# A change to a kernel

A Trainium2 kernel in raw Bass. Each change is traced through the code before it is run; then its result is given, and at the end why.

## The inputs

From the reference program:

~~~python
D_MODEL = 1024
BATCH = 1
SEQ = 256
DEPTH = 2
HEAD_DIM = 64
ROPE_THETA = 10000.0
RET_HEADS = 4
RET_DK = 64
RET_DV = 64
RET_CHUNK = 128
SWA_Q_HEADS = 6
SWA_KV_HEADS = 2
SWA_WINDOW = 128
SWA_BLOCK = 128
MLA_HEADS = 6
MLA_Q_RANK = 384
MLA_KV_RANK = 256
MLA_NOPE = 64
MLA_ROPE = 32
MLA_V = 64
MLA_BLOCK = 128
RET_W = RET_HEADS * RET_DV
SWA_W = SWA_Q_HEADS * HEAD_DIM
MLA_W = MLA_HEADS * MLA_V
D_MIX = RET_W + SWA_W + MLA_W
IN_SIZES = (
    RET_HEADS * RET_DK,
    RET_HEADS * RET_DK,
    RET_W,
    RET_W,
    SWA_Q_HEADS * HEAD_DIM,
    SWA_KV_HEADS * HEAD_DIM,
    SWA_KV_HEADS * HEAD_DIM,
    MLA_Q_RANK,
    MLA_KV_RANK,
    MLA_ROPE,
)
IN_COLS = sum(IN_SIZES)
N_EXPERTS = 16
N_GROUPS = 4
EXPERTS_PER_GROUP = N_EXPERTS // N_GROUPS
TOP_K = 2
D_EXPERT = 256
DEEPNORM_ALPHA = (2 * DEPTH) ** 0.25
DEEPNORM_BETA = (8 * DEPTH) ** -0.25
LN_EPS = 1e-5
RMS_EPS = 1e-6
NEG_INF = -1e30
DEPTH_2 = 1
N_ATTN_HEADS = 8
ATTN_WIDTH = N_ATTN_HEADS * HEAD_DIM
def setup_inputs(seed=0):
    out = dict(first_inputs(seed))
    for name, value in second_inputs(seed + 1).items():
        if name != "x":
            out[name + "_2"] = value
    return out
def setup_inputs(seed=0):
    import zlib
    import numpy as np
    out = dict(_drawn_inputs(seed))
    spreads = {}
    factors = {'ret_gn_w': 8.0,
     'swa_sinks': 8.0,
     'mla_q_norm_w': 5.343,
     'mla_kv_norm_w': 5.265,
     'norm1_g_2': 4.31,
     'conv_b_2': 6.33,
     'b_rg_2': 38.221,
     'b_ig_2': 32.626,
     'q_norm_g_2': 8.0,
     'k_norm_g_2': 8.0,
     'norm2_g_2': 9.439}
    for name, (base, spread) in spreads.items():
        noise = np.random.default_rng([zlib.crc32(name.encode()), seed]).standard_normal(out[name].shape)
        drawn = base * np.exp(spread * noise) if base else spread * noise
        out[name] = __import__('jax').numpy.asarray(drawn.astype(out[name].dtype))
    for name, factor in factors.items():
        out[name] = (out[name] * factor).astype(out[name].dtype)
    return out
~~~

## The kernel

This version passes the check below. Parts that the changes do not touch are left out, as marked.

~~~python
from contextlib import ExitStack
import numpy as np
import concourse.bass as bass
from concourse import mybir
P = 128
SEQ, D, NL = 256, 1024, 2
T = SEQ // P
KD = D // P
HD = 64
RET_H, SWA_H, SWA_KV, MLA_H = 4, 6, 2, 6
Q_RANK, KV_RANK, NOPE, ROPE_D, MLA_VD = 384, 256, 64, 32, 64
DQ = NOPE + ROPE_D
N_EXP, N_GRP, D_EXP = 16, 4, 256
# ... lines 14 to 18 left out
C_MLA = (RET_H + SWA_H) * HD // P
# ... lines 20 to 23 left out
C_RQ, C_RV, C_SQ, C_SK, C_SV, C_CQ, C_KR = 0, 512, 1024, 1408, 1536, 1664, 2304
N_LAT = Q_RANK + KV_RANK + ROPE_D
N_SWA = C_CQ - C_SQ
F32 = mybir.dt.float32
F32R = mybir.dt.float32r
ALU = mybir.AluOpType
ACT = mybir.ActivationFunctionType
AX = mybir.AxisListType
# ... lines 32 to 39 stand in the diff
    ("mla_k0", 4), ("mla_k1", 5), ("mla_k2", 6), ("mla_v0", 7), ("mla_v1", 0),
    ("mla_q_swap0", 2), ("mla_q_swap1", 1), ("mla_q_swap2", 3), ("mla_kr_swap", 4),
    ("ret_s0", 5), ("ret_s1", 6), ("ret_s2", 7), ("ret_s3", 0), ("ret_o", 4),
# ... lines 43 to 53 left out
FINAL_JOBS = [
# ... lines 55 to 62 left out
    ("sfx4", 4), ("sfx5", 5), ("sfx6", 4), ("sfx7", 5),
    ("att0", 6), ("att1", 7), ("out2", 2), ("out3", 3),
    ("n2T0", 0), ("n2T1", 1), ("n2T2", 2), ("n2T3", 3),
# ... lines 66 to 71 stand in the diff
            "ff0": N_CHUNK // 2, "ff1": N_CHUNK // 2}
def place_jobs(jobs):
    count, where = [0] * 8, {}
    for name, bank in jobs:
# ... lines 76 to 78 left out
def tables():
# ... lines 80 to 100 left out
    low = (i // HD == j // HD).astype(np.float64)
# ... lines 102 to 121 left out
    def __init__(self, eng, sem, start=0):
        self.eng, self.sem, self.start, self.n = eng, sem, start, 0
# ... lines 124 to 127 left out
def build(nc, a, out):
    ctx = ExitStack()
    with ctx:
        def sb(name, shape):
            return ctx.enter_context(nc.sbuf_tensor(name, shape, F32))
        def sem(name):
            return ctx.enter_context(nc.semaphore(name))
# ... lines 135 to 138 left out
        def over(name, where, word, shape):
            return nc.alloc_sbuf_tensor_at(name, shape, F32R, offset=place[where] + 4 * word)
        tab = sb("tab", [P, TABLE_W])
        X = sb("X", [P, T, D])
        XT = region("XT", [P, KD, SEQ])
        LNB = sb("LNB", [P, 2, D])
        WA = region("WA", [P, 9472])
        WE = region("WE", [P, 12480])
        WB = region("WB", [P, KD * D])
        AC = region("AC", [P, 10240])
        small = sb("small", [P, 1400])
        UNIT = 2048
        W_LAT_END = KD * N_LAT
        E_SLOT = 6240
        WH = [over("WH0", "AC", 0, [P, UNIT]), over("WH1", "AC", 2 * UNIT, [P, UNIT]), over("WH2", "AC", 4 * UNIT, [P, UNIT]),
              over("WH3", "WB", 0, [P, UNIT])]
        WL = [over("WL0", "AC", UNIT, [P, UNIT]), over("WL1", "AC", 3 * UNIT, [P, UNIT]), over("WL2", "WA", W_LAT_END, [P, UNIT]),
              over("WL3", "WB", UNIT, [P, UNIT])]
        XTH = over("XTH", "WA", W_LAT_END + UNIT, [P, KD, SEQ])
        XTL = over("XTL", "WB", 3 * UNIT, [P, KD, SEQ])
# ... lines 159 to 164 stand in the diff
        WH_dn, WL_dn = ([w[:, :].rearrange("p (c n) -> p c n", c=2) for w in part] for part in (WH, WL))
        def tb(name):
            o, w = TABLE_AT[name]
            return tab[:, o:o + w]
        class Arena:
            def __init__(self, tensor, at=0):
                self.t, self.at, self.size = tensor, at, tensor[:, :].shape[1]
            def take(self, *shape):
                w = int(np.prod(shape))
                v = self.t[:, self.at:self.at + w]
                self.at += w
                assert self.at <= self.size, (self.at, self.size)
                if len(shape) == 2:
                    v = v.rearrange("p (a b) -> p a b", b=shape[1])
# ... lines 179 to 189 stand in the diff
            w_gu.append(ar.take(KD, 2 * D_EXP))
            w_dn.append(ar.take(D_EXP // P, D))
        w_gate, w_up = ([w[:, :, n * D_EXP:(n + 1) * D_EXP] for w in w_gu] for n in range(2))
        w_out = Arena(WB).take(KD, D)
        ar = Arena(WA)
        mla_p1, mla_p0, mla_pT = ar.take(MLA_H, SEQ), ar.take(MLA_H, P), ar.take(MLA_H, 3 * P)
        swa_p1, swa_p0, swa_pT = ar.take(SWA_H, SEQ), ar.take(SWA_H, P), ar.take(SWA_H, 3 * P)
        ar = Arena(WB)
        lat_sq, lat_n, lat_rstd = ar.take(5, SEQ), ar.take(5, SEQ), ar.take(2, SEQ)
        rope_m, rope_r, kr_cos = ar.take(MLA_H, SEQ), ar.take(4, SEQ), ar.take(SEQ)
        kr_sin = ar.take(SEQ)
        ar = Arena(WB)
        gates_b = ar.take(N_EXP, SEQ)
        sig = [ar.take(512) for _ in range(2)]
        gatesT = ar.take(SEQ)
        assert ar.at <= 3 * UNIT
        ar = Arena(AC)
# ... lines 207 to 214 stand in the diff
        xl_pad = ar.take(4, SEQ + CONV - 1)
        conv_u, glT, rgT, igT, lruA = (ar.take(4, SEQ) for _ in range(5))
        lruT = Arena(AC, 3 * 1024).take(4, SEQ)
        xn = LNB[:, :, :]
        gel, lruH = LNB[:, 0, :].rearrange("p (a b) -> p a b", b=SEQ), LNB[:, 1, :].rearrange("p (a b) -> p a b", b=SEQ)
        ar = Arena(WB)
        qk_sq, qk_rstd = ar.take(4, 512), ar.take(4, 512)
        square_out = WB[:, 0:D], WA[:, 0:D]
        stS, stL, stW = (Arena(t, at).take(ST_H, 3 * P) for t, at in ((WE, 0), (WE, E_SLOT), (WA, 2 * UNIT)))
        w_bd = sb("w_bd", [P, 2, 4, P])
        ar = Arena(small)
        qn_g, kvn_g, gn_b, sink_b = ar.take(3), ar.take(2), ar.take(256), ar.take(SWA_H)
        router, rbias = ar.take(KD, N_EXP), ar.take(N_EXP)
# ... lines 228 to 256 left out
        def free(name, l, m=0):
            bank, n = count_of(name, l)
            return psum_read[bank], n + m + 1
        def full(name, l, m=0):
            bank, n = count_of(name, l)
            return psum_full[bank], n + m + 1
        def read(name, l, m=0):
            bank, n = count_of(name, l)
            return psum_read[bank], n + m + 2
        def bank(name):
            return psum[(in_layer if name in in_layer else in_final)[name][0]]
        def made(name):
            return psum_full[(in_layer if name in in_layer else in_final)[name][0]], 1
# ... lines 270 to 279 stand in the diff
        lat_squared, kr_copied = sem("lat_squared"), sem("kr_copied")
        rows_turned = sem("rows_turned")
# ... lines 282 to 291 left out
        high_made, low_made = ([sem(f"{n}_made{s}") for s in range(4)] for n in ("high", "low"))
        xt_high, xt_low = sem("xt_high"), sem("xt_low")
        hid_ready = sem("hid_ready")
        dve_moe, dve_fin, act_fin = sem("dve_moe"), sem("dve_fin"), sem("act_fin")
        proj_in = [sem(f"proj_in{s}") for s in range(2)]
        proj_high, proj_low = ([sem(f"proj_{n}{s}") for s in range(3)] for n in ("high", "low"))
# ... lines 298 to 307 left out
        def token(t):
            return slice(t * P, (t + 1) * P)
        def spread(ap, axis, shape):
            return ap.unsqueeze(axis).to_broadcast(shape)
        DVE_LINKS, POOL_LINKS, MOE_LINKS = 33, 2, 2
# ... lines 313 to 318 stand in the diff
        @block.sync
        def _(sp):
            for t in range(T):
# ... lines 322 to 339 stand in the diff
                sp.dma_start(w_out[:, C_MLA:KD, :], wo[:, C_MLA:KD, :]).then_inc(wout2_in, 16)
                def load_gate_up(e, s):
                    sp.dma_start(w_gu[s], a["exp_w_gate_up"][bass.ds(l, 1), bass.ds(e, 1)].rearrange(
                        "o e (p k) n -> p (o e k) n", k=KD)).then_inc(gu_in[s], 16)
                def load_down(e, s):
                    sp.dma_start(w_dn[s], a["exp_w_down"][bass.ds(l, 1), bass.ds(e, 1)].rearrange(
# ... lines 346 to 349 left out
                sp.wait_ge(x1_ready, (l + 1) * T)
                sp.dma_start(LNB[:, 0, :], a["ln2_g"][bass.ds(l, 1)].rearrange("o n -> (o n)").partition_broadcast(P)).then_inc(ln2_in, 16)
                sp.dma_start(LNB[:, 1, :], a["ln2_b"][bass.ds(l, 1)].rearrange("o n -> (o n)").partition_broadcast(P)).then_inc(ln2_in, 16)
                with sp.Fori(1, N_EXP // 2) as m:
                    for s in range(2):
                        sp.wait_ge(low_made[1], unit(1, l, 2 * m + (s - 2)))
                        load_gate_up(2 * m + s, s)
                        sp.wait_ge(low_made[2], unit(2, l, 2 * m + (s - 2)))
                        load_down(2 * m + s, s)
            w2 = a["w_in_2"][0].rearrange("(p k) n -> p k n", k=KD)
            for p, col in enumerate(PROJ_PAIRS):
                if p < 2:
                    sp.wait_ge(low_made[1], unit(1, NL - 1, N_EXP - 2 + p))
                else:
                    u = 2 * p - 3
                    sp.wait_ge(proj_low[u % 3], u // 3 + 1)
                sp.dma_start(w_gu[p % 2], w2[:, :, col:col + 512]).then_inc(proj_in[p % 2], 16)
            for n in ("q0", "q1", "k0", "k1"):
                sp.wait_ge(*read(n, NL))
            wo = a["w_out_2"][0].rearrange("(c p) n -> p c n", p=P)
            sp.dma_start(w_out[:, 0:6, :], wo[:, 0:6, :]).then_inc(wout_in, 16)
            sp.wait_ge(*full("v1", NL))
            sp.dma_start(w_out[:, 6:KD, :], wo[:, 6:KD, :]).then_inc(wout2_in, 16)
            sp.wait_ge(*full("att1", NL))
            def load_up(c, s):
                sp.dma_start(w_gu[s][:, :, 0:FF_CHUNK], a["w_up_2"][0].rearrange("(p k) n -> p k n", k=KD)[
                    :, :, bass.ds(c * FF_CHUNK, FF_CHUNK)]).then_inc(up_in[s], 16)
            def load_ff_down(c, s):
                sp.dma_start(w_dn[s], a["w_down_2"][0].rearrange("(g c p) n -> g p c n", c=2, p=P)[
                    bass.ds(c, 1)].rearrange("g p c n -> p (g c) n")).then_inc(down_in[s], 16)
# ... lines 380 to 382 left out
            with sp.Fori(1, N_CHUNK // 2) as m:
                for s in range(2):
                    sp.wait_ge(low_made[s], unit(s, NL, m - 1))
                    load_up(2 * m + s, s)
                    sp.wait_ge(low_made[2 + s], unit(2 + s, NL, m - 1))
                    load_ff_down(2 * m + s, s)
            o = out.rearrange("o (t p) d -> p (o t) d", p=P)
            for t in range(T):
                sp.wait_ge(*read(f"m{2 * t}", NL))
                sp.wait_ge(*read(f"m{2 * t + 1}", NL))
                sp.dma_start(o[:, t, :], X[:, t, :]).then_inc(stored, 16)
            sp.wait_ge(stored, 16 * T)
        @block.gpsimd
        def _(pool):
            with nc.allow_non_contiguous_dma(reason="small vectors"):
                pool.dma_start(router, a["router_w"].rearrange("(p k) e -> p k e", k=KD)).then_inc(router_in, 16)
                pool.dma_start(rbias, a["router_bias"].partition_broadcast(P)).then_inc(router_in, 16)
            nc.gpsimd.memset(marks[:, 8 + T:9 + T], 0.0).then_inc(k_roped, 1)
            def low_part(slot, raw, n):
                pool.wait_ge(high_made[slot], n)
# ... lines 403 to 408 stand in the diff
                    pool.dma_start(kvn_g, a["mla_kv_norm_w"][bass.ds(l, 1)].rearrange("o (c p) -> p (o c)", p=P)).then_inc(norms_in, 16)
                    pool.dma_start(gn_b, a["ret_gn_w"][bass.ds(l, 1)].rearrange("o n -> (o n)").partition_broadcast(P)).then_inc(norms_in, 16)
# ... lines 411 to 416 stand in the diff
                    pool.wait_ge(*read(name, l))
                    nc.gpsimd.tensor_tensor(rope_r[:, 2 * n:2 * n + 2, :], src, spread(tb("cos_r"), 1, [P, 2, SEQ]),
                                            ALU.mult).then_inc(ret_cos, 1)
                pool.wait_ge(norms_in, (l + 1) * 64)
                for t in range(T):
                    pool.wait_ge(*read(f"ret_vg{t}", l))
                nc.gpsimd.tensor_tensor(ret_g, ret_g, spread(gn_b, 1, [P, T, 256]), ALU.mult).then_inc(ret_gate_w, 1)
                rows = slice(NOPE, DQ)
                cos, shape = tb("cos_m")[rows], [ROPE_D, MLA_H, SEQ]
# ... lines 426 to 428 left out
                link(nc.gpsimd.tensor_tensor(mla_qT[rows], mla_qT[rows], spread(cos, 1, shape), ALU.mult))
                for n in range(3):
                    pool.wait_ge(*read(f"mla_q_swap{n}", l))
                nc.gpsimd.tensor_tensor(mla_qT[rows], mla_qT[rows], rope_m[rows], ALU.add).then_inc(q_roped, 1)
                link(nc.gpsimd.tensor_tensor(kr_cos[rows], krT[rows], cos, ALU.mult))
# ... lines 434 to 448 left out
            with nc.allow_non_contiguous_dma(reason="small vectors"):
# ... lines 450 to 463 left out
                ) + tuple((cw[:, k, :], a["conv_w_2"][0, k].rearrange("(c p) -> p c", p=P)) for k in range(CONV)):
                    pool.dma_start(dst, src).then_inc(final_in, 16)
# ... lines 466 to 488 left out
        def _(act):
# ... lines 490 to 500 left out
            def high_up(slot, raw):
                nc.scalar.copy(WH_up[slot], raw).then_inc(high_made[slot], 1)
            def high_down(slot, s, loaded, n):
                act.wait_ge(loaded[s], n * 16)
                nc.scalar.copy(WH_dn[slot], w_dn[s]).then_inc(high_made[slot], 1)
            def split_xt(prefix, l):
# ... lines 507 to 532 stand in the diff
                nc.scalar.activation(lat_rstd[:, 1, :], bank("lat_ssq")[:, SEQ:2 * SEQ], ACT.Ln, bias=tb("rms_eps"),
                                     scale=1.0 / KV_RANK).then_inc(*took("lat_ssq"))
                act.wait_ge(*read("lat_ssq", l))
# ... lines 536 to 541 stand in the diff
                for t in range(T):
# ... lines 543 to 550 stand in the diff
                softmax_exp("swa", l, swa_p1, swa_p0, 1.0)
                for t in range(T):
                    act.wait_ge(*full(f"mla_v{t}", l))
                    nc.scalar.copy(mla_v[:, t, :], bank(f"mla_v{t}")[:, 0:MLA_H * MLA_VD]).then_inc(*took(f"mla_v{t}"))
                act.wait_ge(*read("ret_o", l))
                nc.scalar.activation(ret_sq, ret_c, ACT.Square).then_inc(gn_squared, 1)
                for h in range(0, 6, 2):
                    act.wait_ge(*full(f"swa_pT{h}", l))
                    nc.scalar.copy(swa_pT[:, h, :], bank(f"swa_pT{h}")[:, 0:3 * P]).then_inc(*took(f"swa_pT{h}"))
                act.wait_ge(gn_var, l + 1)
                nc.scalar.activation(grs, gvar, ACT.Sqrt, bias=tb("ln_eps"), scale=1.0 / HD).then_inc(gn_rooted, 1)
                act.wait_ge(*full("swa_o0", l))
                nc.scalar.copy(XT[:, 2:4, :], bank("swa_o0")[:, :]).then_inc(*took("swa_o0"))
                act.wait_ge(*full("swa_o1", l))
                nc.scalar.copy(XT[:, 4, :], bank("swa_o1")[:, 0:SEQ]).then_inc(*took("swa_o1"))
                act.wait_ge(*full("ret_oT", l))
                nc.scalar.copy(XT[:, 0:2, :], bank("ret_oT")[:, :]).then_inc(*took("ret_oT"))
                softmax_exp("mla", l, mla_p1, mla_p0, DQ ** -0.5)
                for h in range(0, 6, 2):
                    act.wait_ge(*full(f"mla_pT{h}", l))
                    nc.scalar.copy(mla_pT[:, h, :], bank(f"mla_pT{h}")[:, 0:3 * P]).then_inc(*took(f"mla_pT{h}"))
                act.wait_ge(*full("mla_o0", l))
                nc.scalar.copy(XT[:, 5:7, :], bank("mla_o0")[:, :]).then_inc(*took("mla_o0"))
                act.wait_ge(*full("mla_o1", l))
                nc.scalar.copy(XT[:, 7, :], bank("mla_o1")[:, 0:SEQ]).then_inc(*took("mla_o1"))
                act.wait_ge(gu_in[0], (l * (N_EXP // 2) + 1) * 16)
# ... lines 577 to 580 left out
                for n in (0, 2):
                    act.wait_ge(*full(f"x1T{n}", l))
                    nc.scalar.copy(XT[:, 2 * n:2 * n + 2, :], bank(f"x1T{n}")[:, :]).then_inc(*took(f"x1T{n}"))
                split_xt("x1T", l)
                act.wait_ge(*full("router", l))
                nc.scalar.activation(sc, bank("router")[:, 0:2 * N_EXP], ACT.Exp, scale=-1.0).then_inc(*took("router"))
                def gates_to_dram():
                    act.wait_ge(*full("gatesT", l))
                    nc.scalar.copy(gatesT[0:N_EXP, :], bank("gatesT")[0:N_EXP, 0:SEQ]).then_inc(*took("gatesT"))
                    act.wait_ge(*read("gatesT", l))
                    act.dma_start(gates_dram[bass.ds(l, 1)].rearrange("o e t -> (o e) t"), gatesT[0:N_EXP, :]).then_inc(gates_out, 16)
# ... lines 592 to 595 left out
                def expert_step(m, s, first=False, last=False):
                    e = 2 * m + s
                    if not first:
                        act.wait_ge(hid_ready, hidden(l, e - 2))
# ... lines 600 to 621 left out
            def high_unit(u):
                if u % 2 == 0:
                    act.wait_ge(proj_in[u // 2 % 2], (u // 4 + 1) * 16)
                if u >= 3:
                    act.wait_ge(*full(PROJ_JOBS[u - 3], NL))
                nc.scalar.copy(PH[u % 3][:, :, :], (w_gate, w_up)[u % 2][u // 2 % 2]).then_inc(proj_high[u % 3], 1)
# ... lines 628 to 753 left out
        def _(pe):
            def product(dst, pairs, first=True, last=True):
                for n, (lhsT, rhs) in enumerate(pairs):
                    ins = nc.tensor.matmul(dst, lhsT, rhs, start=first and n == 0, stop=last and n == len(pairs) - 1)
                return ins
            def features(w, cols, act_T=None):
                return [(w[:, k, cols], XT[:, k, :]) for k in range(KD)]
            def rows(w, cols, t):
                return [(XT[:, k, token(t)], w[:, k, cols]) for k in range(KD)]
            def split_features(slot, cols):
                parts = []
                for k in range(KD):
                    high, low = WH_up[slot][:, k, cols], WL_up[slot][:, k, cols]
# ... lines 767 to 775 left out
            def split_down(slot, n, s, names, l, first, last):
# ... lines 777 to 779 left out
                for c in range(2):
                    high, low = HIDH[s][:, c, token(n // 2)], HIDL[s][:, c, token(n // 2)]
# ... lines 782 to 786 left out
            def transpose_rows(prefix, src, l, ready, n_ready):
                for t in range(T):
                    pe.wait_ge(ready, n_ready + (t + 1))
                    for n in range(4):
                        name = f"{prefix}{n}"
                        if t == 0:
                            pe.wait_ge(*free(name, l))
# ... lines 794 to 796 left out
                        if t == T - 1:
                            ins.then_inc(*made(name))
            def transposes_read(prefix, l):
                for n in range(4):
                    pe.wait_ge(*read(f"{prefix}{n}", l))
            def tile_of(name, n, w=SEQ):
                return bank(name)[:, n * w:(n + 1) * w]
            def probs_T(name, h, p1, p0, l):
                job = f"{name}_pT{h}"
                pe.wait_ge(*free(job, l))
# ... lines 807 to 809 left out
                nc.tensor.transpose(bank(job)[:, 2 * P:3 * P], p1[:, h, P:2 * P], ident).then_inc(*made(job))
# ... lines 811 to 816 left out
            def scores(name, kq, l):
                for n in range(3):
                    job = f"{name}_s1_{n}"
                    pe.wait_ge(*free(job, l))
                    for h in (2 * n, 2 * n + 1):
# ... lines 822 to 825 left out
                        ins = nc.tensor.matmul(tile_of(job, h % 2), qT[:, P:2 * P], kT, start=True, stop=True)
                    ins.then_inc(*made(job))
                for n, heads in enumerate((range(4), range(4, 6))):
                    job = f"{name}_s0_{n}"
                    pe.wait_ge(*free(job, l))
                    for h in heads:
# ... lines 832 to 834 left out
                            pe.wait_ge(rows_turned, l * 2 + 2)
                        ins = nc.tensor.matmul(tile_of(job, h % 4, P), qT[:, 0:P], kT[:, 0:P], start=True, stop=True)
                    ins.then_inc(*made(job))
# ... lines 838 to 882 stand in the diff
                    nc.tensor.matmul(bank(job)[:, :], tb("swap_r"), src, start=True, stop=True).then_inc(*made(job))
                scores("swa", lambda h: (swa_kT[(h // 3) * HD:(h // 3 + 1) * HD, :],
                                         swa_qT[(h // 3) * HD:(h // 3 + 1) * HD, h % 3, :]), l)
                pe.wait_ge(wup_in, (l + 1) * 32)
                for n in range(3):
                    pe.wait_ge(*free(f"mla_q{n}", l))
                    pe.wait_ge(*read("lat2", l))
                    for h in (2 * n, 2 * n + 1):
                        ins = product(tile_of(f"mla_q{n}", h % 2)[0:DQ], [
                            (w_uq[:, c, h * DQ:(h + 1) * DQ], lat_n[:, c, :]) for c in range(3)])
                    ins.then_inc(*made(f"mla_q{n}"))
                for n in range(3):
                    pe.wait_ge(*free(f"mla_k{n}", l))
                    for h in (2 * n, 2 * n + 1):
                        ins = product(tile_of(f"mla_k{n}", h % 2)[0:NOPE], [
                            (w_ukv[:, c, h * P:h * P + NOPE], lat_n[:, 3 + c, :]) for c in range(2)])
                    ins.then_inc(*made(f"mla_k{n}"))
                for t in range(T):
                    pe.wait_ge(*free(f"mla_v{t}", l))
                    product(bank(f"mla_v{t}")[:, 0:384].rearrange("p (h d) -> p h d", d=MLA_VD), [
                        (lat_n[:, 3 + c, token(t)], w_ukv[:, c, :].rearrange("p (h d) -> p h d", d=P)[:, :, NOPE:P])
                        for c in range(2)]).then_inc(*made(f"mla_v{t}"))
                turn = slice(NOPE, DQ)
                for n in range(3):
                    pe.wait_ge(*free(f"mla_q_swap{n}", l))
                    nc.tensor.matmul(bank(f"mla_q_swap{n}")[:, :], tb("swap_m")[turn, :], mla_qT[turn, 2 * n:2 * n + 2, :],
                                     start=True, stop=True).then_inc(*made(f"mla_q_swap{n}"))
                pe.wait_ge(*free("mla_kr_swap", l))
                pe.wait_ge(kr_copied, l + 1)
                nc.tensor.matmul(bank("mla_kr_swap")[:, 0:SEQ], tb("swap_m")[turn, :], krT[turn, :],
                                 start=True, stop=True).then_inc(*made("mla_kr_swap"))
                pe.wait_ge(ret_roped, (l + 1) * 2)
                for h in range(RET_H):
                    job, part = f"ret_s{h}", slice((h % 2) * HD, (h % 2 + 1) * HD)
                    pe.wait_ge(*free(job, l))
                    key_major_scores(bank(job), ret_kT[part, h // 2, :], ret_qT[part, h // 2, :]).then_inc(*made(job))
# ... lines 919 to 926 left out
                ins.then_inc(*made("ret_o"))
                def attend(name, pT, value):
                    for h in range(6):
                        job = f"{name}_o{h // 4}"
                        if h % 4 == 0:
                            pe.wait_ge(*free(job, l))
                        pe.wait_ge(*read(f"{name}_pT{h}", l))
                        dst = tile_of(job, (h // 2) % 2)[(h % 2) * HD:(h % 2 + 1) * HD, :]
                        ins = weighted_values(dst, value(h, 0), value(h, 1), pT[:, h, :])
                        if h in (3, 5):
                            ins.then_inc(*made(job))
# ... lines 938 to 976 left out
                def ready(n):
                    pe.wait_ge(xt_low, l * 4 + n + 1)
# ... lines 979 to 1013 left out
            def unit_ready(u):
                pe.wait_ge(proj_low[u % 3], u // 3 + 1)
            def project(u, ready=None):
                job = PROJ_JOBS[u]
                unit_ready(u)
                pe.wait_ge(*free(job, l))
                for c in range(2):
                    for k in range(KD):
                        if ready and c == 0 and k % 2 == 0:
                            ready(k // 2)
                        high, low = (w[u % 3][:, k, c * P:(c + 1) * P] for w in (PH, PL))
                        ins = product(tile_of(job, c), [(high, XTH[:, k, :]), (high, XTL[:, k, :]), (low, XTH[:, k, :])],
                                      k == 0, k == KD - 1)
                ins.then_inc(*made(job))
# ... lines 1028 to 1058 left out
            def z_of(h):
                job, part = f"z{h}", slice((h % 2) * HD, (h % 2 + 1) * HD)
# ... lines 1061 to 1093 left out
            for h in range(ST_H):
# ... lines 1095 to 1098 left out
                dst = tile_of(job, (h // 2) % 2)[(h % 2) * HD:(h % 2 + 1) * HD, :]
# ... lines 1100 to 1133 left out
        def _(dve):
            v = nc.vector
            def layer_norm(l, link, which, jobs, loaded, done):
                for t in range(T):
                    for half in range(2):
                        job = jobs[2 * t + half]
                        part = X[:, t, half * 512:(half + 1) * 512]
                        dve.wait_ge(*full(job, l))
                        v.scalar_tensor_tensor(part, part, ALPHA, bank(job)[:, :], ALU.mult, ALU.add).then_inc(*took(job))
# ... lines 1143 to 1158 left out
            def softmax_scores(name, l, link, p1, p0, mask, scale):
# ... lines 1160 to 1175 left out
                if name == "swa":
# ... lines 1177 to 1179 left out
                    v.tensor_tensor(sk_e, sinks, mx[name], ALU.subtract)
# ... lines 1181 to 1189 left out
                                    ).then_inc(normed[name], 1)
            def evacuate(job, dst, l, rows=slice(0, P), w=512):
                dve.wait_ge(*full(job, l))
# ... lines 1193 to 1199 stand in the diff
            def split_hidden(link, s):
                h = sig[s].rearrange("p (a b) -> p a b", b=SEQ)
                link(v.tensor_copy(HIDH[s][:, :, :], h))
                v.tensor_tensor(HIDL[s][:, :, :], h, HIDH[s][:, :, :].bitcast(F32), ALU.subtract).then_inc(hid_ready, 1)
            def low_down(slot, s, n):
                dve.wait_ge(high_made[slot], n)
                v.tensor_tensor(WL_dn[slot], w_dn[s], WH_dn[slot].bitcast(F32), ALU.subtract).then_inc(low_made[slot], 1)
            for b in range(8):
                v.memset(marks[:, b:b + 1], 0.0).then_inc(psum_read[b], 1)
            v.memset(marks[:, 9 + T:10 + T], 0.0).then_inc(hid_ready, 1)
            for t in range(T):
                dve.wait_ge(x_in[t], 16)
# ... lines 1212 to 1219 stand in the diff
                dve.wait_ge(rstd_ready, l + 1)
                for n in range(5):
                    job, kv = f"lat{n // 2}", n >= 3
# ... lines 1223 to 1227 left out
                for n, (dst, job) in enumerate(((ret_qT, "ret_q_swap"), (ret_kT, "ret_k_swap"))):
                    dve.wait_ge(ret_cos, l * 2 + n + 1)
                    dve.wait_ge(*full(job, l))
                    v.tensor_tensor(dst, bank(job)[:, :].rearrange("p (a b) -> p a b", b=SEQ),
                                    spread(tb("sin_r"), 1, [P, 2, SEQ]), ALU.mult).then_inc(*took(job))
                    dve.wait_ge(*read(job, l))
                    v.tensor_tensor(dst, dst, rope_r[:, 2 * n:2 * n + 2, :], ALU.add).then_inc(ret_roped, 1)
# ... lines 1235 to 1237 left out
                for n in range(3):
                    job = f"mla_q_swap{n}"
                    dve.wait_ge(*full(job, l))
                    v.tensor_tensor(rope_m[turn, 2 * n:2 * n + 2, :], bank(job)[turn, :].rearrange("p (a b) -> p a b", b=SEQ),
                                    spread(tb("sin_m")[turn], 1, [ROPE_D, 2, SEQ]), ALU.mult).then_inc(*took(job))
# ... lines 1243 to 1254 left out
                v.tensor_tensor(ret_c, ro, spread(gmu, 2, [P, 8, HD]), ALU.subtract).then_inc(*took("ret_o"))
# ... lines 1256 to 1298 left out
                v.tensor_tensor(gates, e2, spread(gden, 2, [P, T, N_EXP]), ALU.mult).then_inc(gates_ready, 1)
# ... lines 1300 to 1311 left out
                def pair(m, last=False):
# ... lines 1313 to 1316 left out
                with dve.Fori(0, N_EXP // 2 - 1) as m:
                    pair(m)
                pair(N_EXP // 2 - 1, last=True)
                layer_norm(l, link, 2, ("y0", "y1", "y2", "y3"), ln2_in, x_ready)
                assert link.n == DVE_LINKS, link.n
# ... lines 1322 to 1325 left out
            v.tensor_scalar(qg2, qg2, HD ** -0.5, None, ALU.mult)
            v.scalar_tensor_tensor(sp_e, lam, -1.0, lam, ALU.mult, ALU.min).then_inc(consts2, 1)
            def scale_rows(n):
                for t in range(T):
                    dve.wait_ge(rms_rooted, n * T + t + 1)
                    r = rss[:, t:t + 1]
                    v.reciprocal(r, r).then_inc(rms_rstd, 1)
                    dve.wait_ge(rms_rstd, n * T + t + 1)
# ... lines 1334 to 1340 stand in the diff
                    ins.then_inc(*took(f"{prefix}{n}"))
            scale_rows(0)
            low_features("n1T", n1g, 0)
# ... lines 1344 to 1414 left out
            def add_rows(prefix):
                for n in range(4):
                    job, part = f"{prefix}{n}", X[:, n // 2, (n % 2) * 512:(n % 2 + 1) * 512]
# ... lines 1418 to 1447 left out
~~~

## The check

Each version is built for the chip and then run in the instruction-level simulator with its race detector on. The run must end, and the outputs must be finite and agree with the reference within bounds. A version can fail by a data race, a semaphore race, a deadlock, NaN or inf, wrong values, a read of memory that it has not written, or a refusal by the build. The simulator fills memory that was never written with NaN and refuses most reads of bytes that still belong to an earlier tile.

## Change 1, to the kernel above

~~~diff
--- before.py
+++ after.py
@@ -32,8 +32,8 @@
 LAYER_JOBS = [
     ("xT0", 0), ("xT1", 1), ("xT2", 2), ("xT3", 3),
     ("lat0", 4), ("lat1", 5), ("lat2", 6),
-    ("ret_q", 7), ("ret_k", 0), ("lat_ssq", 1),
-    ("swa_q01", 2), ("swa_q2k", 3), ("ret_vg0", 7), ("ret_vg1", 0), ("swa_v", 2),
+    ("swa_v", 2), ("ret_q", 7), ("ret_k", 0), ("lat_ssq", 1),
+    ("swa_q01", 3), ("swa_q2k", 2), ("ret_vg0", 7), ("ret_vg1", 0),
     ("ret_q_swap", 1), ("ret_k_swap", 3),
     ("swa_s1_0", 4), ("swa_s1_1", 5), ("swa_s1_2", 6), ("swa_s0_0", 7), ("swa_s0_1", 0),
     ("mla_q0", 2), ("mla_q1", 1), ("mla_q2", 3),
@@ -66,6 +66,9 @@
     ("m0", 0), ("m1", 1), ("m2", 2), ("m3", 3),
     ("ff0", 4), ("ff1", 5),
 ]
+UNIT_JOBS = ("lat0", "lat1", "lat2", "swa_v", "ret_q", "ret_k", "swa_q01", "swa_q2k")
+UNIT_W = (256, 256, 192, 128, 256, 256, 256, 256, 256, 256)
+UNITS_OF_SLOT = (4, 3, 3)
 PROJ_PAIRS = (2048, 1536, 0, 512, 1024)
 PROJ_JOBS = ("gl0", "gl1", "xl0", "xl1", "q0", "q1", "k0", "k1")
 REPEATED = {"gate0": N_EXP // 2, "up0": N_EXP // 2, "gate1": N_EXP // 2, "up1": N_EXP // 2,
@@ -159,6 +162,9 @@
         E_DN = [KD * 2 * D_EXP, E_SLOT + KD * 2 * D_EXP]
         PH = [over("PH0", "WA", 0, [P, KD, 256]), over("PH1", "WB", 2 * UNIT, [P, KD, 256]), over("PH2", "WE", E_DN[1], [P, KD, 256])]
         PL = [over("PL0", "WA", UNIT, [P, KD, 256]), over("PL1", "WE", E_DN[0], [P, KD, 256]), over("PL2", "XT", 0, [P, KD, 256])]
+        AC_LATE = 3840
+        QH = [over("QH0", "WA", 0, [P, KD, 256]), over("QH1", "WA", 2 * UNIT, [P, KD, 256]), over("QH2", "AC", AC_LATE, [P, KD, 256])]
+        QL = [over("QL0", "WA", UNIT, [P, KD, 256]), over("QL1", "XT", 0, [P, KD, 256]), over("QL2", "AC", AC_LATE + UNIT, [P, KD, 256])]
         HIDH = [over(f"HIDH{s}", "XT", s * 1024, [P, 2, SEQ]) for s in range(2)]
         HIDL = [over(f"HIDL{s}", "XT", s * 1024 + 512, [P, 2, SEQ]) for s in range(2)]
         WH_up, WL_up = ([w[:, :].rearrange("p (k n) -> p k n", k=KD) for w in part] for part in (WH, WL))
@@ -179,11 +185,9 @@
                 elif len(shape) == 3:
                     v = v.rearrange("p (a b c) -> p a b c", b=shape[1], c=shape[2])
                 return v
-        ar = Arena(WA)
-        w_lat, w_rqk = ar.take(KD, N_LAT), ar.take(KD, C_RV)
-        ar = Arena(WE)
-        w_rvg, w_swa = ar.take(KD, 512), ar.take(KD, N_SWA)
-        w_uq, w_ukv = ar.take(Q_RANK // P, MLA_H * DQ), ar.take(KV_RANK // P, MLA_H * (NOPE + MLA_VD))
+        w_uq = Arena(WE, E_DN[0]).take(Q_RANK // P, MLA_H * DQ)
+        w_ukv = Arena(WE, E_DN[1]).take(KV_RANK // P, MLA_H * (NOPE + MLA_VD))
+        assert E_DN[0] + Q_RANK // P * MLA_H * DQ <= E_SLOT
         w_gu, w_dn = [], []
         for s in range(2):
             ar = Arena(WE, s * E_SLOT)
@@ -207,8 +211,11 @@
         ret_qT, ret_kT = ar.take(2, SEQ), ar.take(2, SEQ)
         swa_qT, swa_kT = ar.take(3, SEQ), ar.take(SEQ)
         ret_v, ret_g, swa_v = ar.take(T, 256), ar.take(T, 256), ar.take(T, P)
+        krT = ar.take(SEQ)
+        assert ar.at <= AC_LATE
+        ar = Arena(AC, AC_LATE)
         mla_qT, mla_kT, mla_v = ar.take(MLA_H, SEQ), ar.take(MLA_H, SEQ), ar.take(T, MLA_H * MLA_VD)
-        krT, ret_pT = ar.take(SEQ), ar.take(RET_H, 3 * P)
+        ret_pT = ar.take(RET_H, 3 * P)
         ret_c, ret_sq = ar.take(T * RET_H, HD), ar.take(T * RET_H, HD)
         ar = Arena(AC)
         st_qT, st_kT, st_v = ar.take(4, SEQ), ar.take(4, SEQ), ar.take(T, 512)
@@ -270,10 +277,12 @@
         def took(name):
             return psum_read[(in_layer if name in in_layer else in_final)[name][0]], 1
         ident_in, tab_in, router_in, final_in, bd_in = (sem(n) for n in ("ident_in", "tab_in", "router_in", "final_in", "bd_in"))
-        wlat2_in, wout2_in = sem("wlat2_in"), sem("wout2_in")
+        wout2_in = sem("wout2_in")
         x_in = [sem(f"x_in{t}") for t in range(T)]
-        wlat_in, wrqk_in, wrvg_in, wswa_in, wup_in, wout_in = (
-            sem(n) for n in ("wlat_in", "wrqk_in", "wrvg_in", "wswa_in", "wup_in", "wout_in"))
+        wup_in, wout_in = sem("wup_in"), sem("wout_in")
+        raw0_in, raw_in = sem("raw0_in"), [sem(f"raw_in{s}") for s in range(2)]
+        RAW_DMAS = (4, 10)
+        unit_high, unit_low = ([sem(f"unit_{n}{s}") for s in range(3)] for n in ("high", "low"))
         norms_in, ln1_in, ln2_in, gates_in, gates_out = (sem(n) for n in ("norms_in", "ln1_in", "ln2_in", "gates_in", "gates_out"))
         gu_in, dn_in = [sem(f"gu_in{s}") for s in range(2)], [sem(f"dn_in{s}") for s in range(2)]
         x_ready = sem("x_ready")
@@ -313,6 +322,10 @@
         SLOT_UNITS = (N_EXP + 1, N_EXP, N_EXP - 1, 0)
         def unit(slot, l, e):
             return l * SLOT_UNITS[slot] + e + 1 if SLOT_UNITS[slot] else e + 1
+        def projected(l, u):
+            return l * UNITS_OF_SLOT[u % 3] + u // 3 + 1
+        def raw_unit(u):
+            return (w_gate, w_up)[u % 2][u // 2 % 2][:, :, 0:UNIT_W[u]]
         def hidden(l, e):
             return l * N_EXP + e + 2
         block = ctx.enter_context(nc.Block())
@@ -322,18 +335,26 @@
                 sp.dma_start(X[:, t, :], a["x"][0, t * P:(t + 1) * P, :]).then_inc(x_in[t], 16)
             with sp.Fori(0, NL) as l:
                 w = a["w_in"][bass.ds(l, 1)].rearrange("o (p k) n -> p (o k) n", k=KD)
-                sp.dma_start(w_lat[:, :, 0:2 * P], w[:, :, C_CQ:C_CQ + 2 * P]).then_inc(wlat_in, 16)
-                sp.dma_start(w_lat[:, :, 2 * P:N_LAT], w[:, :, C_CQ + 2 * P:C_CQ + N_LAT]).then_inc(wlat2_in, 16)
+                sp.wait_ge(hid_ready, l * N_EXP + 1)
+                sp.dma_start(w_gate[0], w[:, :, C_CQ:C_CQ + 256]).then_inc(raw0_in, 16)
+                sp.dma_start(w_up[0], w[:, :, C_CQ + 256:C_CQ + 512]).then_inc(raw_in[0], 16)
                 sp.wait_ge(psum_read[3], l * per_layer[3] + 1)
+                sp.dma_start(w_gate[1][:, :, 0:160], w[:, :, C_CQ + 512:C_CQ + N_LAT]).then_inc(raw_in[1], 16)
+                sp.dma_start(w_gate[1][:, :, 160:192], w[:, :, C_CQ:C_CQ + 32]).then_inc(raw_in[1], 16)
+                sp.dma_start(w_up[1][:, :, 0:P], w[:, :, C_SV:C_CQ]).then_inc(raw_in[1], 16)
+                sp.dma_start(w_uq, a["mla_w_uq"][bass.ds(l, 1)].rearrange("o (c p) n -> p (o c) n", p=P)).then_inc(wup_in, 16)
+                sp.dma_start(w_ukv, a["mla_w_ukv"][bass.ds(l, 1)].rearrange("o (c p) n -> p (o c) n", p=P)).then_inc(wup_in, 16)
+                sp.wait_ge(unit_low[1], projected(l, 1))
+                sp.dma_start(w_up[0], w[:, :, C_RQ + 256:C_RV]).then_inc(raw_in[0], 16)
+                sp.dma_start(w_gate[0], w[:, :, C_RQ:C_RQ + 256]).then_inc(raw_in[0], 16)
+                sp.wait_ge(unit_low[0], projected(l, 3))
                 for m in range(3):
                     for g in range(2):
-                        sp.dma_start(w_swa[:, :, m * P + g * HD:m * P + (g + 1) * HD],
-                                     w[:, :, C_SQ + (3 * g + m) * HD:C_SQ + (3 * g + m + 1) * HD]).then_inc(wswa_in, 16)
-                sp.dma_start(w_rqk, w[:, :, C_RQ:C_RV]).then_inc(wrqk_in, 16)
-                sp.dma_start(w_swa[:, :, C_SK - C_SQ:N_SWA], w[:, :, C_SK:C_CQ]).then_inc(wswa_in, 16)
-                sp.dma_start(w_rvg, w[:, :, C_RV:C_SQ]).then_inc(wrvg_in, 16)
-                sp.dma_start(w_uq, a["mla_w_uq"][bass.ds(l, 1)].rearrange("o (c p) n -> p (o c) n", p=P)).then_inc(wup_in, 16)
-                sp.dma_start(w_ukv, a["mla_w_ukv"][bass.ds(l, 1)].rearrange("o (c p) n -> p (o c) n", p=P)).then_inc(wup_in, 16)
+                        sp.dma_start(w_gu[1][:, :, m * P + g * HD:m * P + (g + 1) * HD],
+                                     w[:, :, C_SQ + (3 * g + m) * HD:C_SQ + (3 * g + m + 1) * HD]).then_inc(raw_in[1], 16)
+                sp.dma_start(w_gu[1][:, :, 3 * P:4 * P], w[:, :, C_SK:C_SV]).then_inc(raw_in[1], 16)
+                sp.wait_ge(unit_low[2], projected(l, 5))
+                sp.dma_start(w_gu[0], w[:, :, C_RV:C_SQ]).then_inc(raw_in[0], 16)
                 sp.wait_ge(k_roped, l + 2)
                 wo = a["w_out"][bass.ds(l, 1)].rearrange("o (c p) n -> p (o c) n", p=P)
                 sp.dma_start(w_out[:, 0:C_MLA, :], wo[:, 0:C_MLA, :]).then_inc(wout_in, 16)
@@ -403,6 +424,13 @@
                 nc.gpsimd.tensor_tensor(WL_up[slot], raw, WH_up[slot].bitcast(F32), ALU.subtract).then_inc(low_made[slot], 1)
             with pool.Fori(0, NL) as l:
                 link = Link(pool, pool_link, l * POOL_LINKS)
+                def low_unit(u):
+                    pool.wait_ge(unit_high[u % 3], projected(l, u))
+                    w = UNIT_W[u]
+                    nc.gpsimd.tensor_tensor(QL[u % 3][:, :, 0:w], raw_unit(u), QH[u % 3][:, :, 0:w].bitcast(F32), ALU.subtract
+                                            ).then_inc(unit_low[u % 3], 1)
+                for u in range(5):
+                    low_unit(u)
                 with nc.allow_non_contiguous_dma(reason="small vectors"):
                     pool.wait_ge(x_ready, (l + 1) * T)
                     pool.dma_start(qn_g, a["mla_q_norm_w"][bass.ds(l, 1)].rearrange("o (c p) -> p (o c)", p=P)).then_inc(norms_in, 16)
@@ -411,6 +439,8 @@
                     pool.dma_start(sink_b, a["swa_sinks"][bass.ds(l, 1)].rearrange("o n -> (o n)").partition_broadcast(P)).then_inc(norms_in, 16)
                 pool.dma_start(LNB[:, 0, :], a["ln1_g"][bass.ds(l, 1)].rearrange("o n -> (o n)").partition_broadcast(P)).then_inc(ln1_in, 16)
                 pool.dma_start(LNB[:, 1, :], a["ln1_b"][bass.ds(l, 1)].rearrange("o n -> (o n)").partition_broadcast(P)).then_inc(ln1_in, 16)
+                for u in range(5, 10):
+                    low_unit(u)
                 pool.wait_ge(k_roped, l + 1)
                 pool.wait_ge(tab_in, 16)
                 for n, (src, name) in enumerate(((ret_qT, "ret_q"), (ret_kT, "ret_k"))):
@@ -507,26 +537,46 @@
                 for n in range(4):
                     act.wait_ge(*read(f"{prefix}{n}", l))
                     nc.scalar.copy(XTH[:, 2 * n:2 * n + 2, :], XT[:, 2 * n:2 * n + 2, :]).then_inc(xt_high, 1)
-            act.wait_ge(wlat_in, 16)
+            act.wait_ge(raw0_in, 16)
             act.dma_start(tab[:, P:], a["tables"][:, P:]).then_inc(tab_in, 16)
             def deviations(l, which):
                 for t in range(T):
                     act.wait_ge(ln_var, l * 2 * T + which * T + (t + 1))
                     nc.scalar.activation(lrs[:, t, :], mv2[:, t, 1:2], ACT.Sqrt, bias=tb("ln_eps")).then_inc(ln_rooted, 1)
             with act.Fori(0, NL) as l:
-                for n in (0, 2):
+                def high_unit(u):
+                    if u == 0:
+                        act.wait_ge(raw0_in, (l + 1) * 16)
+                    elif u % 2 == 0 or u == 1:
+                        s = u // 2 % 2
+                        loads = ((1, 3, 4), (3, 10))[s][u // 4]
+                        act.wait_ge(raw_in[s], l * (RAW_DMAS[s] * 16) + loads * 16)
+                    if u >= 3:
+                        act.wait_ge(*full(UNIT_JOBS[u - 3], l))
+                    nc.scalar.copy(QH[u % 3][:, :, 0:UNIT_W[u]], raw_unit(u)).then_inc(unit_high[u % 3], 1)
+                high_unit(0)
+                high_unit(1)
+                for n in range(4):
                     act.wait_ge(*full(f"xT{n}", l))
-                    nc.scalar.copy(XT[:, 2 * n:2 * n + 2, :], bank(f"xT{n}")[:, :]).then_inc(*took(f"xT{n}"))
+                    nc.scalar.copy(XTH[:, 2 * n:2 * n + 2, :], bank(f"xT{n}")[:, :]).then_inc(xt_high, 1)
+                high_unit(2)
+                turn = slice(NOPE, DQ)
                 for n, w in ((0, 512), (1, 512), (2, 256)):
                     act.wait_ge(*full(f"lat{n}", l))
                     nc.scalar.activation(lat_sq[:, 2 * n:2 * n + w // SEQ, :], bank(f"lat{n}")[:, 0:w],
                                          ACT.Square).then_inc(lat_squared, 1)
-                turn = slice(NOPE, DQ)
-                nc.scalar.copy(krT[turn, :], bank("lat2")[turn, SEQ:2 * SEQ]).then_inc(kr_copied, 1)
+                    if n == 2:
+                        nc.scalar.copy(krT[turn, :], bank("lat2")[turn, SEQ:2 * SEQ]).then_inc(kr_copied, 1)
+                    high_unit(3 + n)
+                act.wait_ge(*full("swa_v", l))
+                nc.scalar.copy(swa_v, bank("swa_v")[:, 0:T * P]).then_inc(*took("swa_v"))
+                high_unit(6)
                 act.wait_ge(*full("ret_q", l))
                 nc.scalar.copy(ret_qT, bank("ret_q")[:, :]).then_inc(*took("ret_q"))
+                high_unit(7)
                 act.wait_ge(*full("ret_k", l))
                 nc.scalar.copy(ret_kT, bank("ret_k")[:, :]).then_inc(*took("ret_k"))
+                high_unit(8)
                 act.wait_ge(tab_in, 16)
                 act.wait_ge(*full("lat_ssq", l))
                 nc.scalar.activation(lat_rstd[:, 0, :], bank("lat_ssq")[:, 0:SEQ], ACT.Ln, bias=tb("rms_eps"), scale=1.0 / Q_RANK)
@@ -536,6 +586,7 @@
                 nc.scalar.activation(lat_rstd, lat_rstd, ACT.Exp, scale=-0.5).then_inc(rstd_ready, 1)
                 act.wait_ge(*full("swa_q01", l))
                 nc.scalar.mul(swa_qT[:, 0:2, :], bank("swa_q01")[:, :], HD ** -0.5).then_inc(*took("swa_q01"))
+                high_unit(9)
                 act.wait_ge(*full("swa_q2k", l))
                 nc.scalar.mul(swa_qT[:, 2, :], bank("swa_q2k")[:, 0:SEQ], HD ** -0.5)
                 nc.scalar.copy(swa_kT, bank("swa_q2k")[:, SEQ:2 * SEQ]).then_inc(*took("swa_q2k"))
@@ -543,8 +594,6 @@
                     act.wait_ge(*full(f"ret_vg{t}", l))
                     nc.scalar.copy(ret_v[:, t, :], bank(f"ret_vg{t}")[:, 0:256])
                     nc.scalar.activation(ret_g[:, t, :], bank(f"ret_vg{t}")[:, 256:512], ACT.Silu).then_inc(*took(f"ret_vg{t}"))
-                act.wait_ge(*full("swa_v", l))
-                nc.scalar.copy(swa_v, bank("swa_v")[:, 0:T * P]).then_inc(*took("swa_v"))
                 for n in range(3):
                     act.wait_ge(*full(f"mla_q{n}", l))
                     nc.scalar.copy(mla_qT[0:DQ, 2 * n:2 * n + 2, :], bank(f"mla_q{n}")[0:DQ, :]).then_inc(*took(f"mla_q{n}"))
@@ -838,45 +887,49 @@
             pe.wait_ge(ident_in, 16)
             with pe.Fori(0, NL) as l:
                 transpose_rows("xT", X, l, x_ready, l * T)
-                transposes_read("xT", l)
-                pe.wait_ge(wlat_in, (l + 1) * 16)
-                for n in range(5):
-                    if n == 2:
-                        pe.wait_ge(wlat2_in, (l + 1) * 16)
-                    job = f"lat{n // 2}"
-                    if n % 2 == 0:
-                        pe.wait_ge(*free(job, l))
-                    ins = product(tile_of(job, n % 2), features(w_lat, slice(n * P, (n + 1) * P)))
-                    if n % 2 == 1:
-                        ins.then_inc(*made(job))
-                product(bank("lat2")[NOPE:DQ, SEQ:2 * SEQ], features(w_lat, slice(5 * P, N_LAT))).then_inc(*made("lat2"))
-                pe.wait_ge(wrqk_in, (l + 1) * 16)
-                for n, job in enumerate(("ret_q", "ret_k")):
+                def split_tile(dst, u, c0, ready=None):
+                    for k in range(KD):
+                        if ready and k % 2 == 0:
+                            pe.wait_ge(*ready(k // 2))
+                        high, low = (w[u % 3][:, k, c0:c0 + P] for w in (QH, QL))
+                        ins = product(dst, [(high, XTH[:, k, :]), (high, XTL[:, k, :]), (low, XTH[:, k, :])], k == 0, k == KD - 1)
+                    return ins
+                def split_rows(dst, u, t, w):
+                    high, low = (q[u % 3][:, :, 0:w] for q in (QH, QL))
+                    return product(dst, [pair for k in range(KD) for pair in (
+                        (XTH[:, k, token(t)], high[:, k, :]), (XTH[:, k, token(t)], low[:, k, :]),
+                        (XTL[:, k, token(t)], high[:, k, :]))])
+                def unit_ready(u):
+                    pe.wait_ge(unit_low[u % 3], projected(l, u))
+                def project(u, ready=None):
+                    job = UNIT_JOBS[u]
+                    unit_ready(u)
                     pe.wait_ge(*free(job, l))
-                    for c in range(2):
-                        ins = product(tile_of(job, c), features(w_rqk, slice((2 * n + c) * P, (2 * n + c + 1) * P)))
-                    ins.then_inc(*made(job))
+                    split_tile(tile_of(job, 0), u, 0, ready)
+                    split_tile(tile_of(job, 1), u, HD if job == "lat2" else P).then_inc(*made(job))
+                project(0, lambda n: read(f"xT{n}", l))
+                project(1)
+                project(2)
+                unit_ready(3)
+                pe.wait_ge(*free("swa_v", l))
+                for t in range(T):
+                    ins = split_rows(tile_of("swa_v", t, P), 3, t, P)
+                ins.then_inc(*made("swa_v"))
+                project(4)
+                project(5)
                 pe.wait_ge(tab_in, 16)
                 pe.wait_ge(*free("lat_ssq", l))
                 pe.wait_ge(lat_squared, (l + 1) * 3)
                 product(tile_of("lat_ssq", 0), [(ones, lat_sq[:, c, :]) for c in range(3)])
                 product(tile_of("lat_ssq", 1), [(ones, lat_sq[:, c, :]) for c in (3, 4)]).then_inc(*made("lat_ssq"))
-                pe.wait_ge(wswa_in, (l + 1) * 7 * 16)
-                for n in range(4):
-                    job = ("swa_q01", "swa_q01", "swa_q2k", "swa_q2k")[n]
-                    if n % 2 == 0:
-                        pe.wait_ge(*free(job, l))
-                    ins = product(tile_of(job, n % 2), features(w_swa, slice(n * P, (n + 1) * P)))
-                    if n % 2 == 1:
-                        ins.then_inc(*made(job))
-                pe.wait_ge(wrvg_in, (l + 1) * 16)
+                project(6)
+                project(7)
                 for t in range(T):
                     pe.wait_ge(*free(f"ret_vg{t}", l))
-                    product(bank(f"ret_vg{t}")[:, :], rows(w_rvg, slice(0, 512), t)).then_inc(*made(f"ret_vg{t}"))
-                pe.wait_ge(*free("swa_v", l))
-                for t in range(T):
-                    ins = product(tile_of("swa_v", t, P), rows(w_swa, slice(C_SV - C_SQ, C_CQ - C_SQ), t))
-                ins.then_inc(*made("swa_v"))
+                    for u in (8, 9):
+                        unit_ready(u)
+                        ins = split_rows(tile_of(f"ret_vg{t}", u - 8), u, t, 256)
+                    ins.then_inc(*made(f"ret_vg{t}"))
                 for job, src, name in (("ret_q_swap", ret_qT, "ret_q"), ("ret_k_swap", ret_kT, "ret_k")):
                     pe.wait_ge(*free(job, l))
                     pe.wait_ge(*read(name, l))
@@ -1193,7 +1246,7 @@
                 v.tensor_copy(dst, bank(job)[rows, 0:w]).then_inc(*took(job))
             def low_of_xt(l):
                 for n in range(4):
-                    dve.wait_ge(xt_high, l * 4 + n + 1)
+                    dve.wait_ge(xt_high, l * 8 + 4 + n + 1)
                     part = slice(2 * n, 2 * n + 2)
                     v.tensor_tensor(XTL[:, part, :], XT[:, part, :], XTH[:, part, :].bitcast(F32), ALU.subtract
                                     ).then_inc(xt_low, 1)
@@ -1212,8 +1265,11 @@
                 v.memset(marks[:, 8 + t:9 + t], 0.0).then_inc(x_ready, 1)
             with dve.Fori(0, NL) as l:
                 link = Link(dve, dve_link, l * DVE_LINKS)
-                for n in (1, 3):
-                    evacuate(f"xT{n}", XT[:, 2 * n:2 * n + 2, :], l)
+                for n in range(4):
+                    dve.wait_ge(xt_high, l * 8 + n + 1)
+                    part = slice(2 * n, 2 * n + 2)
+                    v.tensor_tensor(XTL[:, part, :], bank(f"xT{n}")[:, :].rearrange("p (a b) -> p a b", b=SEQ),
+                                    XTH[:, part, :].bitcast(F32), ALU.subtract).then_inc(*took(f"xT{n}"))
                 turn = slice(NOPE, DQ)
                 dve.wait_ge(tab_in, 16)
                 dve.wait_ge(norms_in, (l + 1) * 64)
@@ -1334,7 +1390,7 @@
                     v.tensor_scalar(xn[:, t, :], X[:, t, :], rss[:, t:t + 1], None, ALU.mult).then_inc(rms_rows, 1)
             def low_features(prefix, gain, which):
                 for n in range(4):
-                    dve.wait_ge(xt_high, (NL + which) * 4 + n + 1)
+                    dve.wait_ge(xt_high, (2 * NL + which) * 4 + n + 1)
                     for k in (2 * n, 2 * n + 1):
                         ins = v.scalar_tensor_tensor(XTL[:, k, :], bank(f"{prefix}{n}")[:, (k % 2) * SEQ:(k % 2 + 1) * SEQ],
                                                      gain[:, k:k + 1], XTH[:, k, :].bitcast(F32), ALU.mult, ALU.subtract)
~~~

### Trace

1. Hunks in order.
- LAYER_JOBS: `swa_v` moves early on bank 2; `swa_q01` goes to bank 3, `swa_q2k` to bank 2.
- UNIT_JOBS, UNIT_W, UNITS_OF_SLOT: ten projection units over three slots.
- QH/QL: six overlays in WA, XT and AC, with AC_LATE = 3840.
- w_lat, w_rqk, w_rvg, w_swa vanish; w_uq and w_ukv move onto the w_dn places in WE.
- AC arena: krT moves before AC_LATE; mla_*, ret_pT, ret_c, ret_sq follow it.
- Semaphores: raw0_in, raw_in, unit_high, unit_low replace the weight ones.
- Helpers `projected` and `raw_unit`.
- SP: raw loads into w_gu in waves.
- Pool: `low_unit`, units 0-4, then 5-9.
- ACT: `high_unit`; XTH copied directly from the xT banks; swa_v copied earlier.
- PE: three-term products from QH, QL, XTH, XTL.
- DVE: XTL from the xT banks; xt_high thresholds change to 8 per layer.

2. Space in words. AC early part: 1024 + 1024 + 512 + 512 + 256 + 256 = 3584, under 3840. Late part: 1536 + 1536 + 768 + 1536 + 512 + 512 = 6400, and 3840 + 6400 = 10240, exactly AC's size, so `assert self.at <= self.size` holds. w_uq: 4096 + 3·576 = 5824, below 6240. w_ukv: 10336 + 1536 = 11872, below 12480. QL2 ends at 7936. Nothing overflows.

3. Do the simultaneously live overlays collide? WA holds QH0 0-2048, QL0 2048-4096, QH1 4096-6144 and XTH 7424-9472. WB holds lat_sq through kr_sin, which sum to 6144, and XTL starts at 6144. AC holds QH2 3840-5888 and QL2 5888-7936, above krT's end at 3584. XT holds QL1 alone. They are disjoint.

4. Does QH1 overrun WL2 (WA 5376-7424), which the previous layer's experts read? `high_unit(1)` in layer 1 runs before ACT waits for any xT job. Its data wait is raw_in[0], whose DMA waits only `hid_ready, l * N_EXP + 1`, value 17 in layer 1: hidden values of expert 15, not its down product. That alone would not protect WL2. ACT, however, also supplies ln_rooted through `deviations`, after `act.wait_ge(ln_var, ...)`, and DVE's layer_norm first waits `full(job, l)` on y0 to y3. The call site is left out, but the second norm's sqrt has no other printed source. With ACT in FIFO order, those y waits precede layer 1's first copy. The same chain covers QH0, and Pool's QL0 and QL1 (over HIDH/HIDL), which wait on unit_high.

5. May SP overwrite w_gu[0] at hid_ready 17? Expert 14's raw data is read by the high and low copies. Expert 15's hidden split follows PE's gate and up products of both experts, so these copies finished. w_gu[1], w_uq and w_ukv load after `psum_read[3], l * per_layer[3] + 1`. That requires all of layer 0's bank 3 jobs, y results among them, to be read. In layer 0 the thresholds are 1 and 1, met by DVE's memsets. Closed.

6. Raw counts. raw_in[0]: w_up[0] (1), two ret loads (3), w_gu[0] (4). ACT asks 1 at u=1, 3 at u=4, 4 at u=8. raw_in[1]: three loads, then six plus one gives 10; ACT asks 3 at u=2 and 10 at u=6. RAW_DMAS is (4, 10). Layer 1 starts at 64 and 160, so u=1 waits 80 and u=2 waits 208. The Trainium skill warns that two DMAs in flight may fill a count between them. Here every wait names the total issued so far on that semaphore, and the next wave waits for unit_low of the preceding wave. No mixture exists.

7. Which unit holds which columns? u=0 is w_gate[0], u=1 w_up[0], u=2 w_gate[1], u=3 w_up[1], u=4 and u=5 slot 0 again, u=6 and u=7 slot 1, u=8 and u=9 slot 0. The loads put latent 0-511 in 0 and 1, latent 512-671 in 2, sv in 3, RQ in 4, the next 256 in 5, swa q pairs in 6, q2 and k in 7, RV/gate in 8 and 9. Units 0 to 7 match UNIT_JOBS.

8. Does lat2 read unwritten columns? Its second tile starts at c0 = 64 and takes columns 64-191. Columns 160-191 are filled by the extra 32-column DMA, and UNIT_W[2] = 192 copies them to QH and QL. Output rows 64-95 are columns 128-159, the rotary key, which is what `bank("lat2")[turn, SEQ:2 * SEQ]` reads.

9. Slot recycling. `projected`: slot 0 has units 0, 3, 6, 9 (values 1-4, then 5-8), and slots 1 and 2 have three each. `high_unit(u)` waits `full(UNIT_JOBS[u - 3], l)`: 3 after lat0, 5 after lat2, 6 after swa_v, 9 after swa_q01. Each job is the last PE reader of that slot. Pool waits the new unit_high before rewriting QL.
Raw recycling: w_gu[0] is rewritten after unit_low[1] of unit 1, with unit 0 earlier on Pool; w_gu[1] after unit 3; w_gu[0] again after unit 5. Each Q7 core takes its share in order, so the completed later unit implies the earlier one.

10. Can the chain deadlock? PE needs low(0), free lat0, and xT reads from DVE. DVE needs xt_high from ACT, reached after high 0 and 1. Then lat0 → high 3, lat1 → high 4 → Pool low 4 → norms DMAs, whose x_ready threshold is already met. DVE waits for norms only after writing all XTL. SP's second wave needs low 1, its third low 3, its fourth low 5; none needs norms or rstd. High 8 precedes the ACT wait on lat_ssq, and PE issues lat_ssq after project(5), with lat_squared at 3. swa_q01 (unit 6) releases high 9, which ret_vg0 needs. The cycle does not close.

11. Banks. Bank 2 runs xT2, swa_v, swa_q2k, mla_q0; bank 3 runs xT3, swa_q01, ret_k_swap. PE issues them in that order, each after `free`. per_layer totals stay the same. For xT banks, DVE reads only after `xt_high, l * 8 + n + 1`, hence after ACT's read of that bank finished: no collision. One increment, DVE's, marks each read. PE's `ready` waits for it, so both XTH and XTL exist.
Each tile's products start at k=0 and end at k=7 before the next tile's start clears the bank's bits, so no open group is disturbed.

12. xt_high counts: layer 0 gives 1-4 for xT and 5-8 for x1T; low_of_xt asks 5-8, layer 1 asks 13-16, the final stage starts at 17 = 2·NL·4 + 1. xt_low is still four per layer, since the new DVE instructions signal psum_read.

13. Later writers over live operands: swa_p* and mla_p* in WA, mla_qT/kT/v and ret_pT in AC, and XT outputs are all fed by PE jobs issued after ret_vg1, so PE reads of QH/QL/XTH are complete. w_out over XTL waits for `k_roped, l + 2`, which follows the mla_q_swap reads. The expert copies over AC come after `full("mla_o1", l)`.

14. Legality and numbers. Pool touches only SBUF; the VectorE subtraction has one PSUM input; both matmul operands are float32r from rounding writers, like PH/XTH. The kept terms high·high, high·low and low·high match the final projections. Outputs are 128 to 256 columns in one bank.

15. Weighing. No fault follows from the printed lines. The riskiest new access is ACT's write of QH1 over WL2 at the layer turn; it closes through `act.wait_ge(ln_var, ...)` behind DVE's `dve.wait_ge(*full(job, l))`, with the call site left out. The forecast is a pass, with a small remaining chance of a race there.

Verdict before the run: it passes the check (chance of passing: 86 in 100).

### Result

The version failed with a data race.

~~~text
RaceCondition: Single-core race (core 0)
READ(AC) without proper synchronization with prior op WRITE(AC) which is Activation instruction #29, but this READ is only synchronized with Activation instructions through #27.
Prior Instruction I-766 : ACT TensorCopy out=[dt.float32@AC_set+1792:[[10240, 128], [1, 256]]] in=[dt.float32@bank2_set+256:[[512, 128], [1, 256]]]  update:S[psum_read2]++1
Current Instruction I-1917 :  PE Matmult wait:S[psum_read4]>=R[PE_tmp_1914] out=[dt.float32@bank4_set:[[512, 128], [1, 256]]] in=[dt.float32@AC_set+1792:[[10240, 64], [1, 256]], dt.float32@AC_set+1152:[[10240, 64], [1, 128]]] start_tensor_calc=True stop_tensor_calc=True tile_size=(64, 128) tile_position=(0, 0) 
~~~

## Trying a fix

AC word 1792 is `swa_kT` (1024 for the `ret` pair, 768 for `swa_qT`). I-766 is ACT's copy of it from bank 2, raising `psum_read2`; I-1917 is the first `swa` score on bank 4, waiting only for `psum_read4`. PE's link to ACT ends at #27, which by print order is `high_unit(9)`, reached through `unit_low`; #28 and #29 read `swa_q2k`. Before the change `swa_q2k` shared bank 3 with `ret_k_swap`, whose `free` waited for that copy. `("swa_q01", 3), ("swa_q2k", 2)` removed this: bank 2's next job, `mla_q0`, comes after the scores. The repair must order the scores after `swa_q2k`'s read. Exchanging the banks would do; an explicit `read` states the dependency independently of placement, and also covers `swa_qT`.

~~~diff
--- before.py
+++ after.py
@@ -935,4 +935,5 @@
                     pe.wait_ge(*read(name, l))
                     nc.tensor.matmul(bank(job)[:, :], tb("swap_r"), src, start=True, stop=True).then_inc(*made(job))
+                pe.wait_ge(*read("swa_q2k", l))
                 scores("swa", lambda h: (swa_kT[(h // 3) * HD:(h // 3 + 1) * HD, :],
                                          swa_qT[(h // 3) * HD:(h // 3 + 1) * HD, h % 3, :]), l)
~~~

The new wait counts #29's own increment, and ACT's earlier `swa_qT` writes precede it. The next raise of `psum_read[2]` belongs to `mla_q0`, which PE issues later, so the wait counts nothing uncounted. ACT reaches the copy without needing a score, so no deadlock arises. Other operands keep waits: `ret_v` through banks 7 and 0, `krT` through `kr_copied`. A later race, hidden by this first message or resting on left-out lines, remains the main risk. Chance of passing: 82 in 100.

The patched version passed the check.

The run confirms that ordering the scores after `swa_q2k`'s read removes the reported race, and no other failure appeared; the patched version was not run on a chip. The patch cures the fault. PE waits only for copies that the scores consume, and no part of the change is given up. The exchange of banks was not run. The other printed waits were not tested one by one.

## Why change 1 failed

The deciding rule is that engines run independently and only semaphores order them; it comes from the Trainium skill, "Trainium Architecture — The Big Picture". Before the change, `free("ret_k_swap")` carried that order as a by-product of bank reuse; afterwards it proved only that `swa_q01` was read. A chip would be exposed too: PE may read stale keys if ACT is late. How often was not measured.

The trace in hindsight. Step 11 stopped too early. Its sentence "PE issues them in that order, each after `free`" is true, but it treats `free` only as protection of the PSUM bank. It assumed, without asking, that moving jobs between banks 2 and 3 left every other dependency in place. No step asked how PE learns that `swa_qT` and `swa_kT` are written in SBUF before `scores("swa", ...)`.

The printed lines showed it. `ret_q_swap` and `ret_k_swap` each have an explicit `pe.wait_ge(*read(name, l))` for their source, but no printed PE wait of the failing version asks for the read of `swa_q2k` before the scores. The patched version adds one.

Step 13 looked at later writers over live operands and not at first readers of new data. Step 15's "No fault follows from the printed lines" is therefore false, and it ranked the QH1 write over WL2 as the riskiest access; the message says nothing of it. The space sums of step 2, the raw counts of step 6 and the `xt_high` thresholds of step 12 hold.

To carry over. When a change moves jobs between PSUM banks or reorders them, list for each job the SBUF tile filled from it and, for each engine that reads the tile, find the wait that orders its first read after the fill. The `free` of the next job on the old bank may have been the only order for that tile.
